# A change to a kernel

A Trainium2 kernel in raw Bass. Each change is traced through the code before it is run; then its result is given, and at the end why.

## The inputs

From the reference program:

~~~python
D_MODEL = 2048
BATCH = 1
SEQ = 512
DEPTH = 1
CHUNK = 64
CONV_WIDTH = D_MODEL
CONV_K = 3
SSM_WIDTH = D_MODEL // 2
SSM_GROUP = 16
SSM_GROUPS = SSM_WIDTH // SSM_GROUP
SSM_STATE = 64
DT_MIN = 0.001
DT_MAX = 0.1
RMS_EPS = 1e-6
_SIZES = (CONV_WIDTH, CONV_WIDTH, CONV_WIDTH, CONV_WIDTH,
          SSM_WIDTH, SSM_WIDTH,
          D_MODEL, D_MODEL)
N_IN = int(sum(_SIZES))
SPLITS = tuple(int(s) for s in np.cumsum(_SIZES)[:-1])
D_MIX = D_MODEL
WIDTH_A = D_MIX // 2
WIDTH_B = D_MIX - WIDTH_A
CHUNK_2 = 128
HEADS_A = 8
DH_A = WIDTH_A // HEADS_A
HEADS_B = 16
DH_B = WIDTH_B // HEADS_B
Q_BLOCK = 128
EPS = 1e-6
SPLIT_SIZES = (WIDTH_A, WIDTH_A, WIDTH_A, WIDTH_B, WIDTH_B, WIDTH_B, WIDTH_B, HEADS_B)
D_IN = sum(SPLIT_SIZES)
_drawn_inputs = setup_inputs
def setup_inputs(seed=0):
    out = dict(first_inputs(seed))
    for name, value in second_inputs(seed + 1).items():
        if name != "x":
            out[name + "_2"] = value
    return out
def setup_inputs(seed=0):
    import zlib
    import numpy as np
    out = dict(_drawn_inputs(seed))
    spreads = {}
    factors = {'norm_g': 5.152,
     'a_re': 64.0,
     'a_im': 64.0,
     'log_dt': 64.0,
     'b_re': 64.0,
     'b_im': 64.0,
     'c_re': 64.0,
     'c_im': 64.0,
     'b_glu': 200.0,
     'b_ada_2': 4.881,
     'ln_v_b_2': 8.0,
     'd_skip': 3.435,
     'w_glu': 4.84,
     'w_out_b': 2.993}
    for name, (base, spread) in spreads.items():
        noise = np.random.default_rng([zlib.crc32(name.encode()), seed]).standard_normal(out[name].shape)
        drawn = base * np.exp(spread * noise) if base else spread * noise
        out[name] = __import__('jax').numpy.asarray(drawn.astype(out[name].dtype))
    for name, factor in factors.items():
        out[name] = (out[name] * factor).astype(out[name].dtype)
    return out
~~~

## The kernel

This version passes the check below. Parts that the changes do not touch are left out, as marked.

~~~python
import numpy as np
import concourse.bass as bass
from concourse import mybir
F32 = mybir.dt.float32
F32R = mybir.dt.float32r
I32 = mybir.dt.int32
ALU = mybir.AluOpType
ACT = mybir.ActivationFunctionType
AX = mybir.AxisListType.X
EPS = 1e-6
KB = 1024
BASE = 16512
MAGIC = 12582912.0
NW = 3
NB = 3
AHEAD = 2
RING = 3
P0 = (0, 512, 896, 1152)
AB = (4, 5, 6, 7)
# ... lines 20 to 25 stand in the diff
    "xT", "w1", "wg", "wa", "wb", "wo", "w2", "wvv", "wf", "w3", "ada", "cols", "are", "aim", "ldt",
    "bstk", "cre", "cim", "wsT", "bsb",
]
# ... lines 29 to 41 stand in the diff
    "att_s": 4, "att_v": 16, "att_a": 4, "att_t": 4, "att_ca": 2, "att_cv": 2, "att_o": 1, "att_y": 1,
    "ug_a": 2, "ug_m": 1, "ug_p": 1, "ws": 16, "ws_p": 1, "con_pe": 1, "con_v": 1, "ln_v": 1, "ln_a": 1,
    "mix_pe": 1, "mix_v": 2, "y_a": 1, "y_v": 1, "x_v": 2, "x_a": 1, "x_p": 1,
    "n_pe": 1, "n_v": 1, "n_a": 1, "n_p": 1,
}
class Plan:
# ... lines 48 to 73 stand in the diff
            self.proj("wg", [t["wg"][m, 0]])
        for m in range(16):
            self.proj("wb", [t["wb"][m, 0]])
        for m in range(16):
            self.proj("wo", [t["wo"][m, c] for c in range(2)])
        for part in (2, 3):
            self.proj("seq", [t["wvv"][part, c] for c in range(8)])
        for j in range(8):
            for m in (24 + j, 32 + j, 48 + j):
                self.proj("qkg", [w2[m, c] for c in range(2)])
# ... lines 84 to 86 left out
        for part in (0, 1):
            self.proj("seq", [t["wvv"][part, c] for c in range(8)])
        for h in range(4, 8):
            for m in (h, 16 + h):
                self.proj("ug", [w2[m, c] for c in range(2)])
        for m in range(16):
            self.proj("w3", [t["w3"][m, c] for c in (1, 0)])
        self.n_units = len(self.item_of)
    def chunk(self, src):
# ... lines 96 to 101 stand in the diff
        self.ada_of[len(self.items)] = i
        self.item_of_ada.append(len(self.items))
        self.items.append(src)
        n = len(self.item_of) - AHEAD
        self.ada_at.setdefault(n, []).append(i)
        if i % 16 == 15:
            self.reduce_at[n + 4] = i // 16
    def proj(self, stage, srcs):
        self.projections.append((stage, [self.chunk(x) for x in srcs]))
    def stage(self, name):
        return [p for p, (stage, _) in enumerate(self.projections) if stage == name]
    def units(self, p):
        return self.projections[p][1]
    def last(self, p):
        return self.projections[p][1][-1]
def program(nc, t, out):
    plan = Plan(t)
    sem = {n: nc.alloc_semaphore("s_" + n) for n in SIGNALS}
    w_in = [nc.alloc_semaphore(f"w_in{i}") for i in range(NW)]
# ... lines 121 to 123 left out
    spilled = [nc.alloc_semaphore(f"spilled{i}") for i in range(2)]
    si_in = [nc.alloc_semaphore(f"si_in{i}") for i in range(2)]
    x1_out = [nc.alloc_semaphore(f"x1_out{i}") for i in range(2)]
    y_out = [nc.alloc_semaphore(f"y_out{i}") for i in range(4)]
    def nth(name, i, k=None):
        return sem[name], SIGNALS[name] * i + (SIGNALS[name] if k is None else k)
    def at(name, kb, shape, dt=F32):
# ... lines 131 to 137 stand in the diff
    mL = at("mL", 32, [128, 16, 512], F32R)
    X1 = at("X1", 0, [128, 16, 512])
    QA = at("QA", 0, [128, 2, 2, 512], F32R)
# ... lines 141 to 144 left out
    KBT = [[at(f"KB{i}{j}", kb, [128, 512], F32R) for j, kb in enumerate(kbs)]
           for i, kbs in enumerate(((26, 28), (30, 196)))]
    WS = at("WS", 0, [128, 8, 128])
# ... lines 148 to 153 left out
    AH, AL = at("AH", 64, [128, 16, 512], F32R), at("AL", 96, [128, 16, 512], F32R)
# ... lines 155 to 159 left out
    CB = at("CB", 64, [128, 2, 32, 32])
# ... lines 161 to 165 left out
    BRAW = at("BRAW", 92, [96, 2, 2, 128])
    BSTK = at("BSTK", 94, [96, 2, 2, 128], F32R)
    URAW = at("URAW", 96, [96, 2, 512])
# ... lines 169 to 175 stand in the diff
    U = at("U", 164, [128, 8, 512])
    VV = at("VV", 164, [128, 4, 1024])
    SO = at("SO", 180, [128, 2, 512])
    SI = at("SI", 184, [128, 2, 512])
    T = at("T", 188, [128, 4, 512])
    CV = at("CV", 196, [128, 514])
    EI = at("EI", 196, [16, 512], I32)
    ACC = at("ACC", 198.25, [128, 1024])
# ... lines 184 to 187 left out
    WFH, WFL = at("WFH", 33, [128, 16, 16], F32R), at("WFL", 34, [128, 16, 16], F32R)
    ncol = sum(n for _, n in COLS)
    PC = at("PC", 202.25, [128, ncol])
    ONE = at("ONE", 203.25, [128, 128])
    IDT = at("IDT", 203.75, [128, 128])
    CAU = at("CAU", 204.25, [128, 128])
    MOD = at("MOD", 204.75, [128, 48])
# ... lines 195 to 197 left out
    RSA = at("RSA", 205.75, [128, 512])
# ... lines 199 to 208 left out
    col, k0 = {}, 0
    for name, n in COLS:
        col[name] = PC[:, k0:k0 + n]
# ... lines 212 to 216 left out
    def PRq(q, k=None):
        o = 64 * q * (q + 1)
        return PR[:, o:o + 128 * (q + 1)] if k is None else PR[:, o + 128 * k:o + 128 * k + 128]
    def PTk(k):
        return PT[:, P0[k]:P0[k] + 512 - 128 * k]
    are, aim, ldt, dt, zr, zi, en, er, mag = (sm(i) for i in range(9))
# ... lines 223 to 237 stand in the diff
    for i, p in enumerate(spill_p):
        read[p] = [nth("sp_v", i)]
    for c in range(16):
        read[a_p[4 * c]] = [nth("a_a", c, 1)]
        read[a_p[4 * c + 1]] = [nth("a_v", c, 1)]
        read[a_p[4 * c + 2]] = [nth("a_v", c, 6)]
        read[a_p[4 * c + 3]] = [nth("a_v", c, 7)]
    for d in range(16):
        read[wa_p[d]] = [nth("ma", d)]
# ... lines 247 to 257 left out
    bank_of, bank_free, n, before = {}, {}, 0, [[], [], []]
    for p, (stage, _) in enumerate(plan.projections):
# ... lines 260 to 263 left out
        else:
            bank_of[p] = n % RING
            bank_free[p] = before[n % RING]
# ... lines 267 to 277 stand in the diff
            i = at_item[0]
            at_item[0] += 1
            if i >= len(plan.items):
                return
            if i - NW in plan.ada_of:
                e.wait_ge(sem["ada_v"], plan.ada_of[i - NW] + 1)
            elif i >= NW:
                e.wait_ge(*lo_done[plan.unit_of[i - NW]])
            e.dma_start(W[:, i % NW, :], plan.items[i]).then_inc(w_in[i % NW], 16)
        def unit():
            n = at_unit[0]
            at_unit[0] += 1
            if n + AHEAD < plan.n_units:
                while at_item[0] <= plan.item_of[n + AHEAD] + NW:
                    fetch()
            return n
        def load(src):
            i = loads[0] % 2
            loads[0] += 1
            e.dma_start(SI[:, i, :], src).then_inc(si_in[i], 16)
        def ssm():
# ... lines 299 to 304 left out
            def stack_load(j):
# ... lines 306 to 310 left out
                src = U[32 * (j % 4):32 * (j % 4) + 32, j // 4, :]
                for z in range(3):
                    e.dma_start(URAW[32 * z:32 * z + 32, s, :], src).then_inc(stk_u[s], 16)
# ... lines 314 to 318 left out
            stack_load(2)
            stack_load(3)
            for _ in range(4):
# ... lines 322 to 331 stand in the diff
            while done[0] < ssm_phases(n):
                next(beside, None)
                done[0] += 1
        e.dma_start(PC[:, :], t["cols"]).then_inc(sem["par"], 16)
        for i in range(8):
            if i in (0, 1, 4):
                fetch()
            e.dma_start(XS[:, 2 * i:2 * i + 2, :],
                        t["xT"][2 * i:2 * i + 2].rearrange("k p s -> p k s")).then_inc(x_in[i], 16)
# ... lines 341 to 364 stand in the diff
        for g in range(8):
            e.wait_ge(*(nth("g_v", g - 2, 2) if g >= 2 else nth("ma", 14 + g)))
            load(scratch["zb"][g])
            unit()
        for d in range(16):
            e.wait_ge(*(nth("b_v", d - 2, 1) if d >= 2 else nth("g_v", 6 + d, 2)))
            load(scratch["gb"][d])
            unit()
        for d in range(16):
            e.wait_ge(*(nth("o_v", d - 2, 1) if d >= 2 else nth("b_v", 14 + d, 1)))
# ... lines 375 to 377 left out
        e.wait_ge(sem["used"], plan.last(wo_p[-1]) + 1)
# ... lines 379 to 384 left out
        for _ in range(8):
# ... lines 386 to 400 left out
        for _ in range(16):
# ... lines 402 to 405 left out
        for _ in range(16):
            unit()
        for _ in range(16):
# ... lines 409 to 419 left out
                e.wait_ge(sem["n_v"], final_v[h, d2])
                if d in X2_POOL or d - 1 in X2_POOL:
                    e.wait_ge(sem["n_p"], final_p[h, d2])
# ... lines 423 to 426 left out
    def pe_program(e):
        at_unit = [0]
        def unit():
            n = at_unit[0]
            at_unit[0] += 1
            if n in plan.reduce_at:
                cb = plan.reduce_at[n]
                e.wait_ge(*nth("ada_v", cb))
                if cb > 0:
                    e.wait_ge(*nth("mod", cb - 1))
                else:
                    e.wait_ge(*nth("skip", 7))
                for q in range(8):
                    mm = e.matmul(bank[3][:, q:q + 1], ACC[:, 128 * q:128 * q + 128], ONE[:, 0:1],
                                  start=True, stop=True)
                mm.then_inc(sem["ada_pe"], 1)
            e.wait_ge(*lo_done[n])
            return n
# ... lines 445 to 448 left out
        def products(n, p, kc, k_first, k_last, XH, XL, ready=None):
            s, b = n % NB, bank_of[p]
            for k8 in range(8):
# ... lines 452 to 458 left out
                mm = triple(bank[b][:, :], WH[:, s, c], WL[:, s, c], XH(k), XL(k), k == k_first, k == k_last)
            mm.then_inc(sem["used"], 1)
        def project(p, XH, XL, ready=None, order=(0, 1), beside=None):
            for kc in order:
                n = unit()
                if beside is not None:
                    beside(n)
                products(n, p, kc, 8 * order[0], 8 * order[-1] + 7, XH, XL, ready)
        def token_sums(b, xs, qs=range(4)):
            for q in qs:
                for i, x in enumerate(xs):
                    mm = e.matmul(bank[b][:, q:q + 1], x[:, q4[q]], ONE[:, 0:1], start=i == 0, stop=i == len(xs) - 1)
            mm.then_inc(sem["sums"], 1)
        def spread(i, b, qs=range(4)):
            for q in qs:
                mm = e.matmul(bank[b][:, q4[q]], R4(i)[:, q:q + 1].to_broadcast([128, 128]), IDT[:, :],
                              start=True, stop=True)
            mm.then_inc(sem["spread"], 1)
        def ssm():
            for _ in range(PARAM_PHASES - 2):
                yield
            def drive(j):
                b, s = 4 + 2 * (j % 2), j % 2
                e.wait_ge(*nth("ssm_lu", j))
                e.wait_ge(*nth("ssm_lb", j))
                if j >= 2:
                    e.wait_ge(*nth("ssm_v", j - 2, 4))
# ... lines 486 to 512 stand in the diff
                next(beside, None)
                done[0] += 1
        def h_ready(k):
            e.wait_ge(*nth("xl", k))
        xh, xl = (lambda k: hH[:, k, :]), (lambda k: hL[:, k, :])
        for kc in range(2):
            for p in range(2):
                n = unit()
                products(n, u_p[p], kc, 0, 15, xh, xl, h_ready if p == 0 else None)
                if (kc, p) == (1, 0):
                    e.wait_ge(*nth("xacc", 15))
                    e.wait_ge(*nth("const", 4))
                    token_sums(3, [SO[:, 0, :]])
        e.wait_ge(sem["rms_v"], 6)
# ... lines 527 to 540 stand in the diff
            e.wait_ge(*nth("yb_v", k))
        for g, p in enumerate(wg_p):
            project(p, lambda k: ybH[:, k, :], lambda k: ybL[:, k, :], yb_ready if g == 0 else None, (0,))
        def b_ready(k):
            e.wait_ge(*nth("g_v", k))
        for d, p in enumerate(wb_p):
            project(p, lambda k: BH[:, k, :], lambda k: BL[:, k, :], b_ready if d == 0 else None, (0,))
        def m_ready(k):
            e.wait_ge(*nth("b_v", k))
# ... lines 550 to 559 left out
        def seq_project(i, beside=None):
            p = seq_p[i]
            for kc, n in enumerate(plan.units(p)):
# ... lines 563 to 566 left out
                for k2 in range(2):
# ... lines 568 to 571 left out
                    for q in range(4):
# ... lines 573 to 578 left out
                        mm = e.matmul(o, h2L[:, k, q4[q]], wh, start=False, stop=k == 15)
                        if k == 15 and q < 3:
                            mm.then_inc(sem["seq_q"], 1)
                mm.then_inc(sem["used"], 1)
        seq_project(0)
        e.wait_ge(sem["wfs_v"], 1)
        for k in range(16):
            mm = triple(fps, WFH[:, k, :], WFL[:, k, :], h2H[:, k, :], h2L[:, k, :], k == 0, k == 15)
        mm.then_inc(sem["fps"], 1)
        seq_project(1)
        def attention():
            for h in range(16):
# ... lines 591 to 606 left out
                for kt in range(4):
                    for q in range(kt, 4):
                        mm = e.transpose(bank[AB[kt]][:, q4[q]], PRq(q, kt), IDT[:, :])
# ... lines 610 to 614 left out
                for kt in range(4):
                    e.wait_ge(*nth("att_cv" if kt % 2 else "att_ca", h, kt // 2 + 1))
                    mm = e.matmul(o[:, 128 * kt:512], VV[:, kt, 64 * h:64 * h + 64], PTk(kt),
# ... lines 618 to 626 left out
        def constants():
            yield
            for h in range(8):
# ... lines 630 to 632 left out
                mm = e.matmul(bank[4 + h // 4][:, q4[h % 4]], ONE[:, :], WS[:, h, :], start=h % 4 == 0,
# ... lines 634 to 636 left out
        def mix(h):
# ... lines 638 to 642 left out
            for q in range(4):
                mm = e.matmul(bank[b][:, q4[q]], VV[:, q, 128 * h:128 * h + 128], WS[:, h, :],
                              start=q == 0, stop=q == 3, skip_group_check=True)
            mm.then_inc(sem["mix_pe"], 1)
        const = constants()
        seq_project(3, lambda n: next(const, None) if n % 4 == 0 else None)
        for _ in const:
# ... lines 650 to 659 left out
        units = [unit(), unit()]
        for h in range(2):
# ... lines 662 to 664 left out
            for i, (n, kc) in enumerate(zip(units, (1, 0))):
                for k8 in range(8):
# ... lines 667 to 674 left out
                    mm = triple(bank[b][:, half[h]], WH[:, n % NB, c], WL[:, n % NB, c],
# ... lines 676 to 681 left out
    def act_program(e):
        at_unit = [0]
        def hi(n):
# ... lines 685 to 687 left out
                e.wait_ge(sem["used"], n - NB + 1)
            e.activation(WH[:, n % NB, :], W[:, i % NW, :], ACT.Copy).then_inc(sem["hi"], 1)
        def unit():
            n = at_unit[0]
            at_unit[0] += 1
            if AHEAD < n + AHEAD + 1 <= plan.n_units and n > 0:
                hi(n + AHEAD)
            return n
        def projected(p):
            e.wait_ge(sem["used"], plan.last(p) + 1)
# ... lines 698 to 722 left out
        beside, done = ssm(), [0]
        def ssm_until(n):
            while done[0] < ssm_phases(n):
                next(beside, None)
                done[0] += 1
        e.wait_ge(*nth("const", 0))
        root_table()
        e.wait_ge(sem["par"], 16)
        for k in range(16):
# ... lines 732 to 735 left out
            e.activation(hH[:, k, :], XS[:, k, :], ACT.Identity, scale=col["g1"][:, k:k + 1]).then_inc(sem["xh"], 1)
# ... lines 737 to 739 left out
        e.activation(SC[:, :], col["c2"], ACT.Silu).then_inc(sem["silu_c"], 1)
# ... lines 741 to 743 left out
                root(0, 1)
        e.wait_ge(*nth("spread", 0))
        e.activation(RSA[:, :], bank[3][:, :], ACT.Copy).then_inc(sem["rsa"], 1)
# ... lines 747 to 765 stand in the diff
                        e.wait_ge(*nth("a_v", c - 1, 1))
# ... lines 767 to 776 stand in the diff
                for i in range(8):
                    e.activation(U[:, i, :], U[:, i, :], ACT.Gelu_apprx_tanh).then_inc(sem["yb_a"], 1)
                projected(a_p[-1])
            if 1 <= d <= 8:
                i = d - 1
                e.wait_ge(sem["yb_a"], i + 1)
                e.activation(ybH[:, i, :], U[:, i, :], ACT.Copy).then_inc(sem["yb_a"], 1)
            unit()
        for g, p in enumerate(wg_p):
            unit()
# ... lines 787 to 794 stand in the diff
            e.wait_ge(*nth("g_v", g, 2))
            e.activation(BH[:, g, :], o, ACT.Copy).then_inc(sem["g_a"], 1)
        for d, p in enumerate(wb_p):
            unit()
            e.wait_ge(*nth("b_v", d, 2))
            e.activation(mH[:, d, :], T[:, d % 2, :], ACT.Copy).then_inc(sem["b_a"], 1)
        for d, p in enumerate(wo_p):
# ... lines 802 to 810 left out
            e.activation(T[:, 3, :], x, ACT.Square, scale=col["fg"][:, d:d + 1]).then_inc(sem["o_a"], 1)
# ... lines 812 to 829 left out
        for kc in range(8):
# ... lines 831 to 841 left out
        for _ in range(8):
# ... lines 843 to 872 left out
        for j in range(8):
            buf = j % 2
            for i in range(3):
# ... lines 876 to 882 left out
                if i == 0:
                    if j >= 2:
                        e.wait_ge(*nth("att_s", 2 * (j - 2) + 1))
                    for hh in range(2):
                        src = b[rows[hh], :]
# ... lines 888 to 962 left out
            e.wait_ge(sem["n_v"], close_v[h])
# ... lines 964 to 969 left out
    def dve_program(e):
        at_unit = [0]
# ... lines 972 to 976 left out
        def lo(n):
            e.wait_ge(sem["hi"], n + 1)
            s = n % NB
            e.tensor_tensor(WL[:, s, :], W[:, plan.item_of[n] % NW, :], WH[:, s, :].bitcast(F32),
                            ALU.subtract).then_inc(sem["lo_v"], 1)
        def ada_chunk(i):
            item = plan.item_of_ada[i]
            w, c = W[:, item % NW, :], SC[:, i % 16:i % 16 + 1]
            e.wait_ge(w_in[item % NW], 16 * (item // NW + 1))
            if i == 0:
                e.wait_ge(*nth("silu_c", 0))
            if i % 16 == 0:
                if i > 0:
                    e.wait_ge(*nth("mod", i // 16 - 1))
                e.tensor_scalar(ACC[:, :], w, c, None, ALU.mult).then_inc(sem["ada_v"], 1)
            else:
                e.wait_ge(sem["ada_v"], i)
                e.scalar_tensor_tensor(out=ACC[:, :], in0=w, scalar=c, in1=ACC[:, :], op0=ALU.mult,
                                       op1=ALU.add).then_inc(sem["ada_v"], 1)
        def unit():
            n = at_unit[0]
            at_unit[0] += 1
# ... lines 999 to 1009 stand in the diff
            e.wait_ge(sem["used"], plan.last(p) + 1)
        def inv_rms(i, b, sums, root, qs=slice(0, 4), pre=None, times=None):
            r, v, y = R4(i)[:, qs], R4(4)[:, qs], R4(5)[:, qs]
            e.wait_ge(*nth("sums", sums))
            step("rms_v", e.tensor_scalar(v, bank[b][:, qs], 1.0 / 2048, EPS if pre is None else 0.0,
                                          ALU.mult, ALU.add))
            if pre is not None:
# ... lines 1017 to 1051 left out
        def ssm_params():
# ... lines 1053 to 1064 left out
            for i, bits in enumerate((7, 19, 30, 60)):
                part = float(np.floor(rest * 2.0 ** bits) / 2.0 ** bits) if i < 3 else float(rest)
# ... lines 1067 to 1155 left out
        def stack_low(j):
# ... lines 1157 to 1159 left out
            e.tensor_tensor(bl, BRAW[64:96, s, :, :], bl.bitcast(F32), ALU.subtract).then_inc(sem["ssm_lb"], 1)
        def ssm():
            phase = 0
            for _ in ssm_params():
                phase += 1
                if phase == PARAM_PHASES - 4:
                    stack_low(0)
                    stack_low(1)
                yield
# ... lines 1169 to 1182 stand in the diff
                if j > 0:
                    e.wait_ge(*nth("ssm_v", j - 1))
                e.tensor_tensor(v[0], c, br, ALU.mult).then_inc(sem["ssm_v"], 1)
                e.tensor_tensor(v[1], s, bi, ALU.mult).then_inc(sem["ssm_v"], 1)
                e.tensor_tensor(v[2], c, bi, ALU.mult).then_inc(sem["ssm_v"], 1)
                e.tensor_tensor(v[3], s, br, ALU.mult).then_inc(sem["ssm_v"], 1)
# ... lines 1189 to 1191 left out
                e.wait_ge(*nth("ssm_v", j, 2))
                e.tensor_tensor(v[0], v[0], v[1], ALU.add).then_inc(sem["ssm_v"], 1)
                e.wait_ge(*nth("ssm_v", j, 4))
                e.tensor_tensor(v[2], v[2], v[3], ALU.subtract).then_inc(sem["ssm_v"], 1)
                e.wait_ge(*nth("ssm_v", j, 5))
                e.tensor_tensor_scan(v[1], decay, v[0], 0.0, ALU.mult, ALU.add).then_inc(sem["ssm_v"], 1)
                yield
                e.wait_ge(*nth("ssm_v", j, 6))
                e.tensor_tensor_scan(v[3], decay, v[2], 0.0, ALU.mult, ALU.add).then_inc(sem["ssm_v"], 1)
                e.wait_ge(*nth("ssm_v", j, 7))
                e.tensor_tensor(v[0], c, v[1], ALU.mult).then_inc(sem["ssm_v"], 1)
# ... lines 1203 to 1210 stand in the diff
                e.tensor_tensor(v[0], s, v[1], ALU.mult).then_inc(sem["ssm_v"], 1)
                e.tensor_tensor(v[2], c, v[3], ALU.mult).then_inc(sem["ssm_v"], 1)
                e.wait_ge(*nth("ssm_v", j, 13))
                e.tensor_tensor(hi_, v[0], v[2], ALU.add).then_inc(sem["ssm_v"], 1)
# ... lines 1215 to 1220 stand in the diff
            while done[0] < ssm_phases(n):
                next(beside, None)
                done[0] += 1
        e.wait_ge(sem["par"], 16)
        for k in range(16):
            if k in (0, 2, 8):
                lo({0: 0, 2: 1, 8: 2}[k])
            e.wait_ge(*nth("xh", k))
            e.scalar_tensor_tensor(out=hL[:, k, :], in0=XS[:, k, :], scalar=col["g1"][:, k:k + 1],
                                   in1=hH[:, k, :].bitcast(F32), op0=ALU.mult,
                                   op1=ALU.subtract).then_inc(sem["xl"], 1)
# ... lines 1232 to 1236 left out
        for m, p in enumerate(u_p):
            if m >= 2:
                for _ in range(2):
# ... lines 1240 to 1254 stand in the diff
        cv = CV[:, 2:514]
        o = T[:, 1, :]
        for c in range(16):
# ... lines 1258 to 1265 stand in the diff
                    if c > 0:
                        e.wait_ge(*nth("a_v", c - 1, 5))
                    e.tensor_tensor(cv, bank[bank_of[p]][:, :], T[:, 0, :], ALU.mult).then_inc(sem["a_v"], 1)
                    e.wait_ge(*nth("a_v", c, 1))
# ... lines 1270 to 1277 stand in the diff
                        e.scalar_tensor_tensor(out=o, in0=CV[:, x:512 + x], scalar=taps[x], in1=o, op0=ALU.mult,
                                               op1=ALU.add).then_inc(sem["a_v"], 1)
                if i == 2:
                    projected(p)
                    e.wait_ge(*nth("a_v", c, 5))
                    e.tensor_tensor(o, o, bank[bank_of[p]][:, :], ALU.mult).then_inc(sem["a_v"], 1)
                if i == 3:
                    projected(p)
                    if c > 0:
                        e.wait_ge(*nth("a_v", c - 1, 8))
# ... lines 1288 to 1300 stand in the diff
                i = d - 1
                e.wait_ge(sem["yb_a"], 8 + i + 1)
                e.tensor_tensor(ybL[:, i, :], U[:, i, :], ybH[:, i, :].bitcast(F32),
                                ALU.subtract).then_inc(sem["yb_v"], 1)
            unit()
            projected(p)
            e.tensor_tensor(MA[:, d, :], bank[bank_of[p]][:, :], gate_in(at_load), ALU.mult).then_inc(sem["ma"], 1)
            at_load += 1
        for g, p in enumerate(wg_p):
            unit()
            o = T[:, g % 2, :]
            e.wait_ge(*nth("g_a", g, 1))
            e.tensor_tensor(o, o, U[:, g, :], ALU.mult).then_inc(sem["g_v"], 1)
            si = gate_in(at_load)
            at_load += 1
            e.wait_ge(*nth("g_v", g, 1))
            e.tensor_tensor(o, o, si, ALU.mult).then_inc(sem["g_v"], 1)
            e.wait_ge(*nth("g_a", g, 2))
            e.tensor_tensor(BL[:, g, :], o, BH[:, g, :].bitcast(F32), ALU.subtract).then_inc(sem["g_v"], 1)
        for d, p in enumerate(wb_p):
# ... lines 1321 to 1325 left out
            if d >= 2:
                e.wait_ge(*nth("b_v", d - 2))
            else:
                e.wait_ge(*nth("g_v", 6 + d))
            e.tensor_tensor(o, bank[bank_of[p]][:, :], si, ALU.mult).then_inc(sem["b_v"], 1)
            e.wait_ge(*nth("b_v", d, 1))
            e.tensor_tensor(o, o, MA[:, d, :], ALU.add).then_inc(sem["b_v"], 1)
            e.wait_ge(*nth("b_a", d))
            e.tensor_tensor(mL[:, d, :], o, mH[:, d, :].bitcast(F32), ALU.subtract).then_inc(sem["b_v"], 1)
        e.tensor_scalar(g2s, MOD[:, 16:32], 1.0, None, ALU.add).then_inc(sem["gm"], 1)
# ... lines 1336 to 1342 stand in the diff
            unit()
            x = X1[:, d, :]
            projected(p)
            si = gate_in(at_load)
            at_load += 1
            e.tensor_tensor(x, bank[bank_of[p]][:, :], si, ALU.add).then_inc(sem["o_v"], 1)
# ... lines 1349 to 1415 left out
        for kc in range(8):
# ... lines 1417 to 1427 left out
        for kc in range(8):
            unit()
            next(logf, None)
        for _ in logf:
# ... lines 1432 to 1506 left out
        for _ in range(8):
# ... lines 1508 to 1597 left out
                                       op1=ALU.mult).then_inc(sem["n_v"], 1)
# ... lines 1599 to 1601 left out
        for h in range(2):
            b = bank_of[w3_p[15]] if h == 0 else tail_bank
            e.wait_ge(*nth("n_pe", h))
            e.scalar_tensor_tensor(out=X2[:, 15, half[h]], in0=bank[b][:, half[h]], scalar=MOD[:, 47:48],
                                   in1=si[:, half[h]], op0=ALU.mult, op1=ALU.add).then_inc(sem["n_v"], 1)
# ... lines 1607 to 1613 left out
            else:
                for d2 in range(2, 5):
                    finish(0, d2)
                inv_rms(2, 5, 4, 4, slice(2, 4))
                for d2 in range(5, 8):
                    finish(0, d2)
                e.wait_ge(sem["n_a"], 4)
# ... lines 1621 to 1636 stand in the diff
                yield
            def stack_low(j):
                ul = USTK[0:32, j % 2, :]
                e.wait_ge(*nth("ssm_a", j, 1))
                e.tensor_tensor(ul, URAW[0:32, j % 2, :], ul.bitcast(F32), ALU.subtract).then_inc(sem["ssm_lu"], 1)
            def table(j, part):
                b = j % 2
                wr = W0[:, 0, j, :].unsqueeze(2).to_broadcast([128, 16, 32])
                wi = W0[:, 1, j, :].unsqueeze(2).to_broadcast([128, 16, 32])
# ... lines 1646 to 1656 stand in the diff
                e.tensor_tensor(o, o, y, ALU.add if part else ALU.subtract).then_inc(sem["ssm_p"], 1)
            stack_low(0)
            stack_low(1)
            for _ in range(4):
                yield
            e.wait_ge(sem["prm_v"], counts["param"])
# ... lines 1663 to 1676 left out
        beside, done = ssm(), [0]
        def ssm_until(n):
            while done[0] < ssm_phases(n):
                next(beside, None)
                done[0] += 1
        e.memset(ONE[:, :], 1.0).then_inc(sem["const"], 1)
        e.memset(IDT[:, :], 0.0).then_inc(sem["const"], 1)
        e.memset(CAU[:, :], 0.0).then_inc(sem["const"], 1)
        e.wait_ge(sem["const"], 2)
        e.affine_select(out=IDT[:, :], in_=IDT[:, :], compare_op=ALU.not_equal, fill=1.0, base=0,
                        pattern=[[-1, 128]], channel_multiplier=1).then_inc(sem["const"], 1)
        e.wait_ge(sem["const"], 3)
        e.affine_select(out=CAU[:, :], in_=CAU[:, :], compare_op=ALU.is_ge, fill=-1e30, base=0,
                        pattern=[[-1, 128]], channel_multiplier=1).then_inc(sem["const"], 1)
        for k in range(16):
            e.wait_ge(*nth("xsq", k))
            if k == 0:
                e.tensor_copy(SO[:, 0, :], T[:, 0, :]).then_inc(sem["xacc"], 1)
# ... lines 1695 to 1711 stand in the diff
            e.tensor_scalar(YK[:, d, :], X1[:, d, :], col["fg"][:, d:d + 1], g2s[:, d:d + 1], ALU.mult,
                            ALU.mult).then_inc(sem["o_p"], 1)
        e.wait_ge(*nth("rc", 0))
# ... lines 1715 to 1736 left out
                e.tensor_tensor(X2[:, d, half[h]], X2[:, d, half[h]], RF[h], ALU.mult).then_inc(sem["n_p"], 1)
                at_n += 1
                final_p[h, d // 2] = at_n
    counts, final_v, final_p, close_v = {}, {}, {}, {}
# ... lines 1741 to 1745 left out
def lay_out(i):
# ... lines 1747 to 1752 left out
    def col(v):
        return v.reshape(-1, 128).T
    w1 = i["w_in"][0]
# ... lines 1756 to 1799 left out
~~~

## The check

Each version is built for the chip and then run in the instruction-level simulator with its race detector on. The run must end, and the outputs must be finite and agree with the reference within bounds. A version can fail by a data race, a semaphore race, a deadlock, NaN or inf, wrong values, a read of memory that it has not written, or a refusal by the build. The simulator fills memory that was never written with NaN and refuses most reads of bytes that still belong to an earlier tile. The race detector takes semaphore waits and drains, with what follows from them, as order. Queue order serves between TensorE's matmuls and transposes, except in the row-tile case below; on another engine it does not order a compute instruction's write after an earlier compute instruction's read, whatever the distance. It also counts as data races, when nothing orders them, two engines on one PSUM bank and 32-partition quadrant, reads included; two matmuls from different row tiles of one tiling mode into one bank and quadrant; and two Pool instructions in which different Q7 cores both read or both write the same 16 partitions, the cores being counted from each operand's start partition. A wait on an engine's compute instruction covers its earlier compute instructions. Most reads of SBUF or PSUM bytes last written under another tensor's name are refused, padding included.

## Change 1, to the kernel above

~~~diff
--- before.py
+++ after.py
@@ -20,6 +20,10 @@
 SEQ_BANKS = (0, 1, 2, 7)
 X2_POOL = (3, 7, 11, 14)
 PARAM_PHASES = 21
+PARAM_UNITS = (4, 26)
+SSM_GATES = 13
+A_GATES = 16
+ADA_ORDER = (2, 3, 0, 1, 4, 5)
 SOFT = (2, 4, 8, 12)
 SCALED = (6, 10, 14, 16)
 PARAMS = [
@@ -29,13 +33,13 @@
 COLS = [("g1", 16), ("fg", 16), ("g2", 16), ("fg2", 16), ("cw", 48), ("bglu", 8), ("dsk", 8),
         ("bada", 48), ("c2", 16), ("lng", 8), ("lnb", 8), ("bf", 1)]
 SIGNALS = {
-    "par": 1, "const": 1, "hi": 1, "lo_v": 1, "lo_p": 1, "used": 1,
+    "par": 1, "const": 1, "hi": 1, "lo_v": 1, "used": 1,
     "xh": 1, "xl": 1, "xsq": 1, "xacc": 1, "silu_c": 1,
     "sums": 1, "rms_v": 1, "rms_a": 1, "spread": 1, "rsa": 1, "u_rd": 1,
     "prm": 16, "prm_v": 1, "cb0": 1, "ssm_v": 14, "ssm_p": 6, "ssm_a": 2, "ssm_lu": 1, "ssm_lb": 1,
     "ssm_bu": 1, "ssm_out": 1, "skip": 1,
     "sp_v": 1, "sp_a": 1, "ada_v": 16, "ada_pe": 1, "mod": 1, "rss": 1,
-    "a_v": 9, "a_a": 3, "a_p": 1, "yb_a": 1, "yb_v": 1, "ma": 1, "g_a": 2, "g_v": 3, "b_v": 3, "b_a": 1,
+    "a_v": 8, "a_a": 2, "a_p": 1, "al_a": 1, "al_v": 1, "yb_a": 1, "yb_v": 1, "ma": 1, "g_a": 2, "g_v": 3, "b_v": 3, "b_a": 1,
     "gm": 1, "o_v": 3, "o_a": 2, "o_p": 1, "rc": 1, "m_v": 1, "m_p": 1, "m_a": 1, "m_l": 1, "res": 1,
     "wf": 16, "wfs_a": 1, "wfs_v": 1, "fps": 1, "fg_v": 1, "seq_q": 3, "sv": 4,
     "q_fill": 1, "q_a": 8, "q_v": 6, "k_row": 64, "k_a": 4, "gate": 1,
@@ -48,26 +52,21 @@
     def __init__(self, t):
         self.items, self.item_of, self.unit_of, self.ada_of = [], [], {}, {}
         self.projections = []
-        self.ada_at, self.reduce_at, self.item_of_ada = {}, {}, []
+        self.ada, self.ada_at, self.reduce_at, self.item_of_ada = [], {}, {}, []
         w1, w2 = t["w1"], t["w2"]
         first = [self.chunk(w1[64 + m, c]) for c in range(2) for m in range(2)]
         self.projections += [("u", [first[0], first[2]]), ("u", [first[1], first[3]])]
         for m in range(2, 8):
             self.proj("u", [w1[64 + m, c] for c in range(2)])
+        for c in range(16):
+            for part in (0, 2, 1, 3):
+                self.proj("a", [w1[16 * part + c, kc] for kc in range(2)])
         for m in range(8):
             self.proj("zb", [w1[72 + m, c] for c in range(2)])
         for m in range(32):
+            if m == SSM_GATES:
+                self.ada = [t["ada"][part, k] for part in ADA_ORDER for k in range(16)]
             self.proj("gate", [w1[80 + m, c] for c in range(2)])
-        n = 0
-        for c in range(16):
-            for part in (0, 2, 1, 3):
-                units = []
-                for kc in range(2):
-                    units.append(self.chunk(w1[16 * part + c, kc]))
-                    if n % 20 < 16 and n < 120:
-                        self.ada_chunk(t["ada"][n // 20, n % 20])
-                    n += 1
-                self.projections.append(("a", units))
         for m in range(16):
             self.proj("wa", [t["wa"][m, c] for c in range(2)])
         for m in range(8):
@@ -96,6 +95,8 @@
         self.unit_of[len(self.items)] = len(self.item_of)
         self.item_of.append(len(self.items))
         self.items.append(src)
+        if self.ada:
+            self.ada_chunk(self.ada.pop(0))
         return len(self.item_of) - 1
     def ada_chunk(self, src):
         i = len(self.ada_of)
@@ -131,7 +132,7 @@
         return nc.alloc_sbuf_tensor_at(name, shape, dt, offset=BASE + int(kb * KB))
     bank = [nc.alloc_psum_tensor(f"bank{i}", [128, 512], F32) for i in range(8)]
     scratch = {n: nc.dram_tensor("scr_" + n, [k, 128, 512], F32, kind="Internal").ap()
-               for n, k in (("zb", 8), ("ga", 16), ("gb", 16), ("x1", 16))}
+               for n, k in (("am", 16), ("zb", 8), ("ga", 16), ("gb", 16), ("x1", 16))}
     hH, hL = at("hH", 0, [128, 16, 512], F32R), at("hL", 32, [128, 16, 512], F32R)
     MA = at("MA", 0, [128, 16, 512])
     ybH, ybL = at("ybH", 32, [128, 8, 512], F32R), at("ybL", 48, [128, 8, 512], F32R)
@@ -169,7 +170,7 @@
     USTK = at("USTK", 100, [96, 2, 512], F32R)
     TAB = at("TAB", 104, [128, 2, 2, 512])
     V = at("V", 112, [128, 4, 512])
-    HH = at("HH", 120, [128, 2, 2, 512])
+    HH = [at(f"HH{i}", kb, [128, 2, 512]) for i, kb in enumerate((120, 124, 72, 198.25))]
     YK = at("YK", 64, [128, 16, 512])
     W = at("W", 128, [128, NW, 1024])
     WH, WL = at("WH", 140, [128, NB, 1024], F32R), at("WL", 152, [128, NB, 1024], F32R)
@@ -223,15 +224,7 @@
     u_p, zb_p, gate_p, a_p, wa_p, wg_p, wb_p, wo_p, seq_p, qkg_p, ug_p, w3_p = (
         plan.stage(s) for s in ("u", "zb", "gate", "a", "wa", "wg", "wb", "wo", "seq", "qkg", "ug", "w3"))
     spill_p = zb_p + gate_p
-    lo_on_pool = {n for p in spill_p for n in plan.units(p) if n % 2 == 0}
-    lo_done, n_v, n_p = [], 0, 0
-    for n in range(plan.n_units):
-        if n in lo_on_pool:
-            n_p += 1
-            lo_done.append((sem["lo_p"], n_p))
-        else:
-            n_v += 1
-            lo_done.append((sem["lo_v"], n_v))
+    lo_done = [(sem["lo_v"], n + 1) for n in range(plan.n_units)]
     read = {}
     for i, p in enumerate(u_p):
         read[p] = [nth("u_rd", i)]
@@ -267,11 +260,13 @@
             before[n % RING] = read[p]
             n += 1
     tail_bank = n % RING
-    tiles_from, tiles_to = plan.units(zb_p[0])[0], plan.last(gate_p[-1])
+    tiles_from, tiles_to = PARAM_UNITS[1], plan.last(gate_p[SSM_GATES - 1])
     def ssm_phases(n):
         if n < tiles_from:
-            return max(0, (n - 4) * PARAM_PHASES // (tiles_from - 4))
-        return PARAM_PHASES + (n - tiles_from + 1) * 128 // (tiles_to - tiles_from + 1)
+            return max(0, (n - PARAM_UNITS[0]) * PARAM_PHASES // (tiles_from - PARAM_UNITS[0]))
+        return PARAM_PHASES + (n - tiles_from + 1) * 130 // (tiles_to - tiles_from + 1)
+    def ada_part(cb):
+        return slice(8 * ADA_ORDER[cb], 8 * ADA_ORDER[cb] + 8)
     def sp_program(e):
         at_item, at_unit, loads = [0], [0], [0]
         def fetch():
@@ -322,10 +317,10 @@
                 yield
             for j in range(32):
                 yield
+                yield
+                yield
                 if j + 4 < 32:
                     stack_load(j + 4)
-                yield
-                yield
                 yield
         beside, done = ssm(), [0]
         def ssm_until(n):
@@ -341,24 +336,28 @@
         for p in u_p:
             for _ in range(2):
                 ssm_until(unit())
+        for c in range(16):
+            for _ in range(8):
+                ssm_until(unit())
+            e.wait_ge(*nth("a_v", c))
+            e.dma_start(scratch["am"][c], SO[:, c % 2, :]).then_inc(spilled[c % 2], 16)
         for s, p in enumerate(spill_p):
             for _ in range(2):
                 ssm_until(unit())
+            c = s - 8 - A_GATES
+            if c >= 0:
+                if c < 2:
+                    e.wait_ge(spilled[c], 16 * 8)
+                else:
+                    e.wait_ge(*nth("al_v", c - 2))
+                load(scratch["am"][c])
             dst = scratch["zb"][s] if s < 8 else scratch["ga"][s - 8] if s < 24 else scratch["gb"][s - 24]
             e.wait_ge(*nth("sp_a", s))
             e.dma_start(dst, SO[:, s % 2, :]).then_inc(spilled[s % 2], 16)
-        for _ in beside:
-            pass
-        for p in a_p:
-            unit()
-            unit()
-        e.wait_ge(spilled[0], 16 * 20)
-        e.wait_ge(spilled[1], 16 * 20)
+        e.wait_ge(spilled[0], 16 * 28)
+        e.wait_ge(spilled[1], 16 * 28)
         for d in range(16):
-            if d == 1:
-                e.wait_ge(*nth("a_v", 15))
-            if d >= 2:
-                e.wait_ge(*nth("ma", d - 2))
+            e.wait_ge(*(nth("ma", d - 2) if d >= 2 else nth("al_v", 14 + d)))
             load(scratch["ga"][d])
             unit()
             unit()
@@ -486,27 +485,30 @@
                 for z in range(2):
                     mm = e.matmul(bank[b + z][:, :], BSTK[:, s, z, :], USTK[:, s, :], start=True, stop=True)
                 mm.then_inc(sem["ssm_bu"], 1)
-            def readout(j):
-                o = bank[3][32 * (j % 4):32 * (j % 4) + 32, :]
-                e.wait_ge(*nth("ssm_v", j))
+            def readout(ut):
+                e.wait_ge(*nth("ssm_v", 4 * ut + 3))
+                if ut >= 1:
+                    e.wait_ge(*nth("skip", ut - 1))
+                for z in range(2):
+                    for i in range(4):
+                        mm = e.matmul(bank[3][32 * i:32 * i + 32, :], CB[:, z, 4 * ut + i, :], HH[i][:, z, :],
+                                      start=z == 0, stop=z == 1, skip_group_check=True)
+                mm.then_inc(sem["ssm_out"], 1)
+            yield
+            e.wait_ge(sem["prm_v"], counts["param"])
+            drive(0)
+            yield
+            for j in range(32):
+                yield
                 if j >= 4 and j % 4 == 0:
-                    e.wait_ge(*nth("skip", j // 4 - 1))
-                e.matmul(o, CB[:, 0, j, :], HH[:, j % 2, 0, :], start=True, stop=False)
-                e.matmul(o, CB[:, 1, j, :], HH[:, j % 2, 1, :], start=False, stop=True).then_inc(sem["ssm_out"], 1)
-            drive(0)
-            yield
-            yield
-            e.wait_ge(sem["prm_v"], counts["param"])
-            for j in range(32):
+                    readout(j // 4 - 1)
+                yield
                 if j + 1 < 32:
                     drive(j + 1)
                 yield
                 yield
-                if j >= 1:
-                    readout(j - 1)
-                yield
-                yield
-            readout(31)
+            yield
+            readout(7)
         beside, done = ssm(), [0]
         def ssm_until(n):
             while done[0] < ssm_phases(n):
@@ -527,14 +529,10 @@
         spread(0, 3)
         for p in u_p[2:]:
             project(p, xh, xl, beside=ssm_until)
-        for p in spill_p:
+        for p in a_p + spill_p:
             project(p, xh, xl, beside=ssm_until)
-        for _ in beside:
-            pass
-        for p in a_p:
-            project(p, xh, xl)
         def a_ready(k):
-            e.wait_ge(*nth("a_v", k))
+            e.wait_ge(*nth("al_v", k))
         for d, p in enumerate(wa_p):
             project(p, lambda k: AH[:, k, :], lambda k: AL[:, k, :], a_ready if d == 0 else None)
         def yb_ready(k):
@@ -747,19 +745,11 @@
         for p in u_p[2:]:
             for _ in range(2):
                 ssm_until(unit())
-        for s, p in enumerate(spill_p):
-            for _ in range(2):
-                ssm_until(unit())
-            e.wait_ge(*nth("sp_v", s))
-            o = SO[:, s % 2, :]
-            e.activation(o, o, ACT.Silu if s < 8 else ACT.Sigmoid).then_inc(sem["sp_a"], 1)
-        for _ in beside:
-            pass
         for c in range(16):
             for i in range(4):
                 p = a_p[4 * c + i]
-                unit()
-                unit()
+                for _ in range(2):
+                    ssm_until(unit())
                 if i == 0:
                     projected(p)
                     if c > 0:
@@ -767,10 +757,18 @@
                     e.activation(T[:, 0, :], bank[bank_of[p]][:, :], ACT.Copy).then_inc(sem["a_a"], 1)
             e.wait_ge(*nth("a_v", c, 7))
             e.activation(T[:, 2, :], T[:, 2, :], ACT.Silu).then_inc(sem["a_a"], 1)
-            e.wait_ge(*nth("a_v", c, 8))
-            if c == 0:
-                e.wait_ge(*nth("skip", 7))
-            e.activation(AH[:, c, :], T[:, 1, :], ACT.Copy).then_inc(sem["a_a"], 1)
+        for s, p in enumerate(spill_p):
+            for _ in range(2):
+                ssm_until(unit())
+            e.wait_ge(*nth("sp_v", s))
+            o = SO[:, s % 2, :]
+            e.activation(o, o, ACT.Silu if s < 8 else ACT.Sigmoid).then_inc(sem["sp_a"], 1)
+            c = s - 8 - A_GATES
+            if c >= 0:
+                if c == 0:
+                    e.wait_ge(*nth("skip", 7))
+                e.wait_ge(si_in[c % 2], 16 * (c // 2 + 1))
+                e.activation(AH[:, c, :], SI[:, c % 2, :], ACT.Copy).then_inc(sem["al_a"], 1)
         for d, p in enumerate(wa_p):
             unit()
             if d == 0:
@@ -787,8 +785,6 @@
             projected(p)
             if g >= 2:
                 e.wait_ge(*nth("g_v", g - 2))
-            else:
-                e.wait_ge(*nth("a_v", 15))
             o = T[:, g % 2, :]
             e.activation(o, bank[bank_of[p]][:, :], ACT.Sigmoid,
                          bias=col["bglu"][:, g:g + 1]).then_inc(sem["g_a"], 1)
@@ -999,11 +995,11 @@
             if n in plan.reduce_at:
                 cb = plan.reduce_at[n]
                 e.wait_ge(*nth("ada_pe", cb))
-                e.tensor_tensor(MOD[:, 8 * cb:8 * cb + 8], bank[3][:, 0:8], col["bada"][:, 8 * cb:8 * cb + 8],
+                e.tensor_tensor(MOD[:, ada_part(cb)], bank[3][:, 0:8], col["bada"][:, ada_part(cb)],
                                 ALU.add).then_inc(sem["mod"], 1)
             for i in plan.ada_at.get(n, ()):
                 ada_chunk(i)
-            if n > 0 and n + AHEAD < plan.n_units and n + AHEAD not in lo_on_pool:
+            if n > 0 and n + AHEAD < plan.n_units:
                 lo(n + AHEAD)
             return n
         def projected(p):
@@ -1169,14 +1165,14 @@
             assert phase == PARAM_PHASES, phase
             v = [V[:, i, :] for i in range(4)]
             def skip_term(ut):
-                e.wait_ge(*nth("ssm_out", 4 * ut + 3))
+                e.wait_ge(*nth("ssm_out", ut))
                 e.wait_ge(*nth("u_rd", ut))
                 e.scalar_tensor_tensor(out=U[:, ut, :], in0=U[:, ut, :], scalar=col["dsk"][:, ut:ut + 1],
                                        in1=bank[3][:, :], op0=ALU.mult, op1=ALU.add).then_inc(sem["skip"], 1)
             for j in range(32):
                 c, s = TAB[:, j % 2, 0, :], TAB[:, j % 2, 1, :]
                 br, bi = bank[4 + 2 * (j % 2)][:, :], bank[5 + 2 * (j % 2)][:, :]
-                hr, hi_ = HH[:, j % 2, 0, :], HH[:, j % 2, 1, :]
+                hr, hi_ = HH[j % 4][:, 0, :], HH[j % 4][:, 1, :]
                 decay = mag[:, j:j + 1].to_broadcast([128, 512])
                 e.wait_ge(*nth("ssm_p", j))
                 e.wait_ge(*nth("ssm_bu", j))
@@ -1203,8 +1199,8 @@
                 e.wait_ge(*nth("ssm_v", j, 8))
                 e.tensor_tensor(v[2], s, v[3], ALU.mult).then_inc(sem["ssm_v"], 1)
                 yield
-                if j >= 2:
-                    e.wait_ge(*nth("ssm_out", j - 2))
+                if j >= 4:
+                    e.wait_ge(*nth("ssm_out", j // 4 - 1))
                 e.wait_ge(*nth("ssm_v", j, 10))
                 e.tensor_tensor(hr, v[0], v[2], ALU.subtract).then_inc(sem["ssm_v"], 1)
                 e.wait_ge(*nth("ssm_v", j, 11))
@@ -1215,6 +1211,7 @@
                 if j >= 1 and j % 4 == 0:
                     skip_term(j // 4 - 1)
                 yield
+            yield
             skip_term(7)
         beside, done = ssm(), [0]
         def ssm_until(n):
@@ -1240,15 +1237,6 @@
                     ssm_until(unit())
             projected(p)
             e.tensor_tensor(U[:, m, :], bank[bank_of[p]][:, :], RSA[:, :], ALU.mult).then_inc(sem["u_rd"], 1)
-        for s, p in enumerate(spill_p):
-            for _ in range(2):
-                ssm_until(unit())
-            projected(p)
-            if s >= 2:
-                e.wait_ge(spilled[s % 2], 16 * (s // 2))
-            e.tensor_tensor(SO[:, s % 2, :], bank[bank_of[p]][:, :], RSA[:, :], ALU.mult).then_inc(sem["sp_v"], 1)
-        for _ in beside:
-            pass
         e.tensor_tensor(RSS, RSA[:, :], RSA[:, :], ALU.mult).then_inc(sem["rss"], 1)
         e.memset(CV[:, 0:2], 0.0).then_inc(sem["rss"], 1)
         e.wait_ge(sem["rss"], 2)
@@ -1258,8 +1246,8 @@
             taps = [col["cw"][:, 16 * i + c:16 * i + c + 1] for i in range(3)]
             for i in range(4):
                 p = a_p[4 * c + i]
-                unit()
-                unit()
+                for _ in range(2):
+                    ssm_until(unit())
                 if i == 1:
                     projected(p)
                     e.wait_ge(*nth("a_a", c, 1))
@@ -1270,8 +1258,7 @@
                     e.tensor_tensor(cv, cv, RSS, ALU.mult).then_inc(sem["a_v"], 1)
                     e.wait_ge(*nth("a_v", c, 2))
                     if c > 0:
-                        e.wait_ge(*nth("a_a", c - 1, 3))
-                        e.wait_ge(*nth("a_v", c - 1, 9))
+                        e.wait_ge(*nth("a_v", c - 1, 8))
                     e.tensor_scalar(o, CV[:, 0:512], taps[0], None, ALU.mult).then_inc(sem["a_v"], 1)
                     for x in (1, 2):
                         e.wait_ge(*nth("a_v", c, 2 + x))
@@ -1288,13 +1275,24 @@
                     e.tensor_tensor(T[:, 2, :], bank[bank_of[p]][:, :], RSA[:, :], ALU.mult).then_inc(sem["a_v"], 1)
                     e.wait_ge(*nth("a_p", c))
                     e.wait_ge(*nth("a_v", c, 6))
-                    e.tensor_tensor(o, o, T[:, 2, :], ALU.mult).then_inc(sem["a_v"], 1)
-                    e.wait_ge(*nth("a_a", c, 3))
-                    e.tensor_tensor(AL[:, c, :], o, AH[:, c, :].bitcast(F32), ALU.subtract).then_inc(sem["a_v"], 1)
+                    if c >= 2:
+                        e.wait_ge(spilled[c % 2], 16 * (c // 2))
+                    e.tensor_tensor(SO[:, c % 2, :], o, T[:, 2, :], ALU.mult).then_inc(sem["a_v"], 1)
+        for s, p in enumerate(spill_p):
+            for _ in range(2):
+                ssm_until(unit())
+            c = s - 8 - A_GATES
+            if c >= 0:
+                e.wait_ge(*nth("al_a", c))
+                e.tensor_tensor(AL[:, c, :], SI[:, c % 2, :], AH[:, c, :].bitcast(F32),
+                                ALU.subtract).then_inc(sem["al_v"], 1)
+            projected(p)
+            e.wait_ge(spilled[s % 2], 16 * (s // 2 + 8))
+            e.tensor_tensor(SO[:, s % 2, :], bank[bank_of[p]][:, :], RSA[:, :], ALU.mult).then_inc(sem["sp_v"], 1)
         def gate_in(i):
             e.wait_ge(si_in[i % 2], 16 * (i // 2 + 1))
             return SI[:, i % 2, :]
-        at_load = 0
+        at_load = 16
         for d, p in enumerate(wa_p):
             unit()
             if 1 <= d <= 8:
@@ -1336,7 +1334,7 @@
         e.wait_ge(sem["gm"], 1)
         e.tensor_tensor(g2s, g2s, col["g2"], ALU.mult).then_inc(sem["gm"], 1)
         for i in range(2):
-            e.wait_ge(spilled[i], 16 * 20)
+            e.wait_ge(spilled[i], 16 * 28)
         e.wait_ge(*nth("b_v", 15))
         for d, p in enumerate(wo_p):
             unit()
@@ -1621,16 +1619,6 @@
                 for d2 in range(8):
                     finish(1, d2)
     def pool_program(e):
-        at_unit = [0]
-        def unit():
-            n = at_unit[0]
-            at_unit[0] += 1
-            m = n + AHEAD
-            if m in lo_on_pool:
-                e.wait_ge(sem["hi"], m + 1)
-                e.tensor_tensor(WL[:, m % NB, :], W[:, plan.item_of[m] % NW, :], WH[:, m % NB, :].bitcast(F32),
-                                ALU.subtract).then_inc(sem["lo_p"], 1)
-            return n
         def ssm():
             e.memset(CB[:, :, :, :], 0.0).then_inc(sem["cb0"], 1)
             for _ in range(PARAM_PHASES - 4):
@@ -1646,11 +1634,11 @@
                 er_ = E0[:, 0, j:j + 1, :].to_broadcast([128, 16, 32])
                 ei = E0[:, 1, j:j + 1, :].to_broadcast([128, 16, 32])
                 o = TAB[:, b, part, :].rearrange("p (a i) -> p a i", i=32)
-                y = T[:, 2 + part, :].rearrange("p (a i) -> p a i", i=32)
+                y = T[:, 3, :].rearrange("p (a i) -> p a i", i=32)
                 if j >= 2 and part == 0:
                     e.wait_ge(*nth("ssm_v", j - 2, 13))
-                if j >= 1:
-                    e.wait_ge(*nth("ssm_p", j - 1, 3 * part + 3))
+                if j >= 1 or part == 1:
+                    e.wait_ge(*(nth("ssm_p", j, 3) if part else nth("ssm_p", j - 1)))
                 e.tensor_tensor(o, er_, wi if part else wr, ALU.mult).then_inc(sem["ssm_p"], 1)
                 e.tensor_tensor(y, ei, wr if part else wi, ALU.mult).then_inc(sem["ssm_p"], 1)
                 e.wait_ge(*nth("ssm_p", j, 3 * part + 2))
@@ -1695,17 +1683,17 @@
             else:
                 e.wait_ge(*nth("xacc", k - 1))
                 e.tensor_tensor(SO[:, 0, :], SO[:, 0, :], T[:, k % 4, :], ALU.add).then_inc(sem["xacc"], 1)
-        for _ in range(4):
-            unit()
-        for p in u_p[2:] + spill_p:
-            for _ in range(2):
-                ssm_until(unit())
-        for _ in beside:
-            pass
+        for n in range(4, plan.units(a_p[0])[0]):
+            ssm_until(n)
         for c in range(16):
+            for i in range(4):
+                for n in plan.units(a_p[4 * c + i]):
+                    ssm_until(n)
             e.wait_ge(*nth("a_a", c, 2))
             e.wait_ge(*nth("rsa", 0))
             e.tensor_tensor(T[:, 2, :], T[:, 2, :], RSA[:, :], ALU.mult).then_inc(sem["a_p"], 1)
+        for _ in beside:
+            pass
         e.wait_ge(sem["gm"], 2)
         for d in range(16):
             e.wait_ge(*nth("o_v", d, 1))
~~~

### Trace

1. Hunks in order.
- Constants: `PARAM_UNITS`, `SSM_GATES = 13`, `A_GATES = 16`, `ADA_ORDER`.
- `SIGNALS`: `lo_p` goes, `a_v` becomes 8, `a_a` becomes 2, and `al_a` and `al_v` are new.
- `Plan`: stage "a" moves ahead of "zb", and ada chunks start at gate 13, one per unit.
- Scratch `am` is new. `HH` becomes four tensors at 120, 124, 72 and 198.25.
- `lo_done` is DVE only. `ssm_phases` runs the tile phases from unit 26 and gives 130 of them.
- SP spills the conv result from `SO` and reloads it through `SI`.
- PE groups four readouts into one `readout(ut)`. "a" runs before the spills.
- ACT makes `AH` from `SI` in the spill loop.
- DVE reorders MOD columns, changes the `ssm_out` waits, writes `SO` in the "a" loop and makes `AL` in the spill loop.
- Pool drops its `lo` work, and `y` becomes `T[:, 3, :]`.

2. Unit numbers. "u" has 4 + 12 = 16 units (0..15), "a" has 128 (16..143), "zb" has 16 (144..159), and gates 0..12 have 26 (160..185). So `tiles_to` is 185 and `tiles_from` is 26, which is 160 units. `ssm_phases(184)` = 21 + 159*130//160 = 150, and `ssm_phases(185)` = 151.

3. Spill semaphores. Each `spilled[i]` takes 8 conv stores and 20 spill stores, 28 in all, matching `16 * 28`. In the "a" loop c = 2 waits for 16 and c = 15 for 112. At s = 0 the wait is `16 * (0 + 8)` = 128. Each later store on a semaphore follows a wait for the one before, through DVE, `sp_v`, ACT and `sp_a`. The counts hold.

4. Reload slots. `load(scratch["am"][c])` for c = 0..15 uses `SI[c % 2]`. From c = 2 it waits `nth("al_v", c - 2)`, and DVE's `al_v` comes after its wait on `al_a`, so both readers of the slot are done. The next loads start at index 16, which agrees with `at_load = 16`: first wait `si_in[0]` at 144. The parity is right.

5. `T[:, 3, :]` as Pool scratch. The "a" stage uses T slots 0, 1 and 2. Part 1 waits for `ssm_p` 3 of its own j and part 0 for all six of j-1, so the reuse of `y` is ordered.

6. Grouped readout. In `readout(ut)` the four matmuls for each z write four different 32-partition ranges of bank 3, each with `start=z == 0`. `first_mm` clears bits per bank and quadrant, as the Trainium skill's PSUM page states, so the four groups do not clear one another. `skip_term(ut)` waits `nth("ssm_out", ut)`, one increment per `ut`, and `readout` waits `skip` of ut-1 before overwriting. This agrees.

7. `HH` reuse. At j = 4 the DVE waits `ssm_out` for group 0, and PE issues that readout in phase 22 + 16 + 1 = 39. DVE waits for it in its third quarter of j = 4, phase 40. No cycle arises.

8. New address of `HH[3]`: 198.25 KB, shape [128, 2, 512], 4 KiB. `ACC` is `at("ACC", 198.25, [128, 1024])`, the same 4 KiB. Can an ada chunk write `ACC` while `HH[3]` is still needed? The first ada item is added with unit 186: `len(self.item_of)` is 187, so `ada_at` gets n = 185.

9. DVE at unit 185. In `ssm_until(unit())`, `unit()` runs `ada_chunk(0)` first. Its waits are `w_in` and `silu_c`; then `e.tensor_scalar(ACC[:, :], w, c, None, ALU.mult)`. PE at unit 185: nineteen yields, two more, 128 for the tiles, one extra, then `readout(7)` in call 151. That call is made by `beside(185)`, and the readout reads `HH[3]` for j = 31.

10. Does anything order that PE read before the `ACC` write? DVE's `projected(p)` for gate 12 comes after both units. The prior `lo(186)` waits for `hi` 187, and ACT's `hi(186)` needs `used` 184, which covers PE only through unit 183. The ada item is 187; its fetch waits `lo_done[184]`, a DVE count. The `skip` 7 wait stands in PE's reduction and ACT's `AH` path, neither before `ada_chunk(0)`. So nothing orders it. PE still has unit 184's products to run before `readout(7)`, so the overwrite is also likely in time.

11. Conv result split. In the spill loop at s = 24, c = 0, DVE runs `e.wait_ge(*nth("al_a", c))`, value 1, before its `sp_v` increment for s = 24. ACT at s = 24 first waits `nth("sp_v", s)`, value 25, and only later increments `al_a`. No other line increments `al_a`. DVE has given 24 by then, so the two wait on each other for ever, on every schedule. This is at unit 192 or 193, after unit 185.

12. `CV` against `EI`. Both lie at 196 KB. `CV` is now written from unit 15 or so, while the parameter phases run until unit 26. The lines that use `EI` are left out, so this stays undecided. The neighbours of `HH[2]` at 72 KB are also partly left out; `CB` ends at 72 KB exactly.

13. Two faults are established. The `ACC` write against PE's read of `HH[3]` at unit 185 is unordered on every schedule, and it is met before the cycle of `al_a` and `sp_v` at s = 24. If conflicts are reported only for a run that ends, the hang would show instead; the read could also be refused as bytes under another name. The forecast is a data race first, with a deadlock behind it.

Verdict before the run: it fails with a data race (chance of passing: 2 in 100).

### Result

The version failed with a data race.

~~~text
RaceCondition: Single-core race (core 0)
READ(HH3_98) without proper synchronization with prior op WRITE(ACC_110) which is DVE instruction #1049, but this READ is only synchronized with DVE instructions through #1046.
Prior Instruction I-2330 : DVE TensorScalarPtr wait:S[s_silu_c]>=1 out=[dt.float32@ACC_110_set:[[1024, 128], [1, 1024]]] in=[dt.float32@W_100_set+1024:[[3072, 128], [1, 1024]], dt.float32@SC_124_set:[[16, 128], [1, 1]]] op0=AluOpType.mult reverse0=False op1=AluOpType.bypass reverse1=False apply_transpose=False is_tensor_scalar_addr=False is_scalar_tensor_tensor=False is_tensor_tensor_scan=False negate_second_output=False  update:S[s_ada_v]++1
Current Instruction I-12992 :  PE Matmult out=[dt.float32@bank3_set+49152:[[512, 32], [1, 512]]] in=[dt.float32@HH3_98_set:[[1024, 128], [1, 512]], dt.float32@CB_83_set+992:[[2048, 128], [1, 32]]] start_tensor_calc=True stop_tensor_calc=False tile_size=(128, 32) tile_position=(0, 96) 
~~~

## Trying a fix

Steps 8 to 10 found this: the prior `WRITE(ACC_110)`, DVE instruction #1049, is `ada_chunk(0)`. PE's current `READ(HH3_98)` of `readout(7)` (`tile_position=(0, 96)`, `CB_83_set+992`) is synchronized with DVE only through #1046. Step 11's cycle needs reordering; likewise `ada_chunk(16)` at unit 201 awaits `mod`, due only at unit 204.

~~~diff
--- before.py
+++ after.py
@@ -107,5 +107,5 @@
         self.ada_at.setdefault(n, []).append(i)
         if i % 16 == 15:
-            self.reduce_at[n + 4] = i // 16
+                self.reduce_at[n + 1] = i // 16
     def proj(self, stage, srcs):
         self.projections.append((stage, [self.chunk(x) for x in srcs]))
@@ -982,4 +982,5 @@
             if i == 0:
                 e.wait_ge(*nth("silu_c", 0))
+                e.wait_ge(*nth("ssm_out", 7))
             if i % 16 == 0:
                 if i > 0:
@@ -1283,11 +1284,11 @@
                 ssm_until(unit())
             c = s - 8 - A_GATES
+            projected(p)
+            e.wait_ge(spilled[s % 2], 16 * (s // 2 + 8))
+            e.tensor_tensor(SO[:, s % 2, :], bank[bank_of[p]][:, :], RSA[:, :], ALU.mult).then_inc(sem["sp_v"], 1)
             if c >= 0:
                 e.wait_ge(*nth("al_a", c))
                 e.tensor_tensor(AL[:, c, :], SI[:, c % 2, :], AH[:, c, :].bitcast(F32),
                                 ALU.subtract).then_inc(sem["al_v"], 1)
-            projected(p)
-            e.wait_ge(spilled[s % 2], 16 * (s // 2 + 8))
-            e.tensor_tensor(SO[:, s % 2, :], bank[bank_of[p]][:, :], RSA[:, :], ALU.mult).then_inc(sem["sp_v"], 1)
         def gate_in(i):
             e.wait_ge(si_in[i % 2], 16 * (i // 2 + 1))
~~~

`ssm_out` 8 follows PE's last `HH[3]` read, and PE needs nothing that DVE issues after unit 184, so the new wait completes. `sp_v` now precedes the wait for `al_a`. The reductions fall at units 201, 217, up to 281, each before the next part overwrites `ACC`. The remaining risk is a left-out tensor that shares `ACC`'s bytes or bank 3 during the later stages. A pass is more likely than not. Chance of passing: 77 in 100.

The patched version passed the check.

The run confirms that the race is gone and that neither feared hang remains; the patched version was not run on a chip. The patch cures the fault, though no run tested the three hunks alone. DVE's first ada chunk can no longer overlap `readout(7)`, and each reduction comes three units sooner. Ending the tile phases two units earlier, through `tiles_to`, would order the first write too.

## Why change 1 failed

The deciding rule is from the code and the message: bytes that one engine reads and another engine then overwrites need a wait between the last old read and the first new write. Before the change `HH` lay at 120 KB, apart from `ACC`. The first ada chunk already came in the unit that ended the SSM work (unit 95), ahead of `for _ in beside: pass`, but it wrote no byte of `HH`.

A chip is exposed too: the Trainium skill's architecture page says engines run independently and calls unsynchronised access to one memory a real hazard, and ACC data could enter the readout.

The trace in hindsight. Steps 8 to 10 decided it, with the right pair and unit.

Step 7 is false in "third quarter of j = 4, phase 40". Counting four phases per j (130 in all), the `ssm_out` wait is in the fourth, phase 41; one yield is likely on left-out lines. No cycle follows either way.

Step 11's deadlock is real in the printed code (no run reached it). The patched version lacks it: DVE now gives `sp_v` before it waits for `al_a`.

The trace missed another hang, which no run reached: with parts of sixteen chunks back to back, DVE waits for a `mod` that it gives itself three units later. The patched version reduces at n + 1, and DVE's `unit()` runs the reduction ahead of the chunk.

Step 12 rested on left-out lines; the same layout passes in the simulator.

To carry over. When a buffer is placed over bytes that another stage writes later, find the first new write in each engine's unit order and check that a wait before it covers the last old read, above all where one call runs the new write before the phase holding that wait.
